# A change to a kernel

A Trainium2 kernel in raw Bass. Each change is traced through the code before it is run; then its result is given, and at the end why.

## The inputs

From the reference program:

~~~python
D_MODEL = 1024
BATCH = 1
SEQ = 512
DEPTH = 1
DEC_BATCH = 8
DEC_SEQ = 8
PAST_LEN = 4096
PAGE_SIZE = 128
POOL_WIDTH = D_MODEL
POOL_WINDOWS = (2, 4, 8, 16)
POOL_GROUPS = len(POOL_WINDOWS)
POOL_GROUP_DIM = POOL_WIDTH // POOL_GROUPS
POOL_BUF = max(POOL_WINDOWS) - 1
LRU_WIDTH = D_MODEL
LRU_HEADS = 8
LRU_HEAD_DIM = LRU_WIDTH // LRU_HEADS
CONV_WIDTH = 4
LRU_C = 8.0
N_BRANCH = 2
IN_WIDTH = POOL_WIDTH + 2 * LRU_WIDTH + N_BRANCH * D_MODEL
PEER_HEADS = 8
PEER_NKEYS = 128
PEER_EXPERTS = PEER_NKEYS * PEER_NKEYS
PEER_TOPK = 16
PEER_DKEY = 256
PEER_DHALF = PEER_DKEY // 2
PEER_BLOCK = 256
NORM_EPS = 1e-6
F32 = jnp.float32
kernel_name = "hybrid_pool_rglru_peer_adaln_step"
~~~

The reference program's inputs, by name, type and shape:

~~~text
x_prompt: float32 [1, 512, 1024]
x_sample: float32 [8, 8, 1024]
c_prompt: float32 [1, 1024]
c_sample: float32 [8, 1024]
state_pool: float32 [1, 8, 15, 1024]
state_conv: float32 [1, 8, 3, 1024]
state_lru: float32 [1, 8, 1024]
norm1: float32 [1, 1024]
norm2: float32 [1, 1024]
w_ada: float32 [1, 1024, 6144]
b_ada: float32 [1, 6144]
w_in: float32 [1, 1024, 5120]
b_gate: float32 [1, 2048]
pool_mix: float32 [1, 4, 256, 256]
pool_scale: float32 [1, 1024]
conv_w: float32 [1, 4, 1024]
conv_b: float32 [1, 1024]
w_rg: float32 [1, 8, 128, 128]
b_rg: float32 [1, 1024]
w_ig: float32 [1, 8, 128, 128]
b_ig: float32 [1, 1024]
lru_lambda: float32 [1, 1024]
w_branch_a: float32 [1, 1024, 1024]
w_branch_b: float32 [1, 1024, 1024]
w_out: float32 [1, 1024, 1024]
w_q: float32 [1, 1024, 2048]
sub_keys: float32 [1, 8, 2, 128, 128]
expert_u: float32 [1, 16384, 1024]
expert_v: float32 [1, 16384, 1024]
final_norm: float32 [1024]
~~~

## The kernel

This version passes the check below. Parts that the changes do not touch are left out, as marked.

~~~python
from contextlib import ExitStack
import concourse.bass as bass
from concourse import mybir
P = 128
D = 1024
KT = D // P
SEQ, SB, ST = 512, 8, 8
NS = SB * ST
NR = SB + 1
WINDOWS = (2, 4, 8, 16)
PB = max(WINDOWS) - 1
CW = 4
CB = CW - 1
HEADS, NKEYS, TOPK = 8, 128, 16
SLOTS = HEADS * TOPK
EPS = 1e-6
LOWEST = -3.0e38
GROUP_P = (128, 384)
GROUP_S = (NS, 0)
N_MAX = max(GROUP_P)
TILES = 5
# ... lines 22 to 28 stand in the diff
ALU, ACT, AX = mybir.AluOpType, mybir.ActivationFunctionType, mybir.AxisListType
PER = {"ada": 24, "modT": 1, "ss1": 1, "xb": 8, "rgig": 16, "yb": 8, "u": 8, "mix": 8, "mg": 16, "bb": 8,
       "ba": 8, "out": 8, "ss2": 1, "q": 16, "tok": 4, "score": 4, "g2": 2}
COLS = {"xb": 4, "u": 0, "yb": 8, "mg": 12, "bb": 0, "ba": 0, "out": 0, "q": 0}
def dense_units(g):
    units = [("norm", g, 0)]
    units += [("xb", g, b) for b in range(4)] + [("yb", g, 0), ("rgig", g, 0), ("yb", g, 1), ("yb", g, 2), ("yb", g, 3)]
    units += [("lru", g, 0)] + [("u", g, b) for b in range(4)]
    units += [("mg", g, b) for b in range(2)] + [("mix", g, 0)] + [("mg", g, b) for b in range(2, 8)]
    units += [(k, g, b) for k in ("ba", "bb", "out") for b in range(4)]
    units += [("norm", g, 1)] + [("q", g, b) for b in range(8)]
# ... lines 40 to 57 stand in the diff
    if kind == "ada":
        return [("ada", 0, i) for i in range(24)] + [("modT", 0, 0)]
    if kind == "norm":
        return [(("ss1", "ss2")[b], g, 0)]
    if kind in COLS:
        return [(kind, g, 2 * b), (kind, g, 2 * b + 1)]
    if kind in ("rgig", "mix"):
# ... lines 65 to 72 stand in the diff
PRODUCTS = [p for unit in SCHEDULE for p in products_of(unit)]
NUMBER = {p: n for n, p in enumerate(PRODUCTS)}
def nth(product):
    kind, g, i = product
    return g * PER[kind] + i + 1
def weight_blocks():
    blocks = []
    for unit in SCHEDULE:
        kind, g, b = unit
        if kind == "ada":
# ... lines 83 to 90 stand in the diff
def trunk(nc, A):
    ctx = ExitStack()
    with ctx:
        def sb(name, shape, dt=F32):
            return ctx.enter_context(nc.sbuf_tensor("t_" + name, shape, dt))
        def sem(name):
            return ctx.enter_context(nc.semaphore(name))
        CEXT = KT * (N_MAX + CB)
        UEXT = KT * (N_MAX + PB)
        NB = KT * N_MAX
# ... lines 101 to 108 left out
        def cols(name, g):
            n = GROUP_S[g] + GROUP_P[g]
            return region(name, KT * n).rearrange("p (k n) -> p k n", k=KT)
# ... lines 112 to 115 left out
        v_rows = sb("v_rows", [P, NV, D])
# ... lines 117 to 120 left out
        ident = sb("ident", [P, P])
        ident2 = sb("ident2", [P, NS])
        select = sb("select", [NR, 2, P])
        inv_count = sb("inv_count", [P, len(WINDOWS), 16])
        iota16 = sb("iota16", [P, 16])
# ... lines 126 to 136 left out
        pool_tail = sb("pool_tail", [P, KT, PB])
# ... lines 138 to 140 left out
        idx0 = sb("idx0", [P, 2, SLOTS], U32)
        gsm0 = sb("gsm0", [P, 2, SLOTS])
        step_idx = sb("step_idx", [P, 2, TOPK], U32)
# ... lines 144 to 150 stand in the diff
        state = tok0[:, 0:2, :].rearrange("p a d -> p (a d)")
        state_pool = state[:, 0:KT * SB * PB].rearrange("p (k b t) -> p k b t", k=KT, b=SB)
        s1 = KT * SB * PB
# ... lines 154 to 159 left out
        choice = region("pool", 12 * SLOTS).rearrange("p (a s) -> p a s", s=SLOTS)
        top_i = choice[:, 0:2, :].bitcast(U32).rearrange("p a (h k) -> p (a h) k", k=TOPK)
        best_j = choice[:, 2, :].bitcast(U32).rearrange("p (h k) -> p h k", k=TOPK)
        part_u = choice[:, 3:5, :].bitcast(U32)
        exps = choice[:, 5, :]
        def idx_of(t):
            return idx0[:, t, :] if t < 2 else choice[:, 4 + t, :].bitcast(U32)
        def gsm_of(t):
            return gsm0[:, t, :] if t < 2 else choice[:, 7 + t, :]
# ... lines 169 to 174 left out
        const_in, c_in, bias_in, norm_in, x_in, state_in = (sem(x) for x in (
            "const_in", "c_in", "bias_in", "norm_in", "x_in", "state_in"))
        weight_in = [sem(f"weight_in{i}") for i in range(NW)]
        ready = {k: sem(f"{k}_ready") for k in PER}
# ... lines 179 to 192 stand in the diff
        def sizes(g):
            return GROUP_S[g], GROUP_P[g], GROUP_S[g] + GROUP_P[g]
        def conv_ext(g):
            s, p, n = sizes(g)
            w = (s // ST) * (ST + CB) + p + CB
            rows = region("conv", KT * w).rearrange("p (k w) -> p k w", k=KT)
            smp = rows[:, :, 0:w - p - CB].rearrange("p k (b t) -> p k b t", t=ST + CB) if s else None
            return smp, rows[:, :, w - p - CB:w]
        def pool_ext(g):
            s, p, n = sizes(g)
            w = (s // ST) * (ST + PB) + p + PB
            rows = region("pool", KT * w).rearrange("p (k w) -> p k w", k=KT)
            smp = rows[:, :, 0:w - p - PB].rearrange("p k (b t) -> p k b t", t=ST + PB) if s else None
            return rows, smp, rows[:, :, w - p - PB:w]
        def queries(g):
            n = sizes(g)[2] + GROUP_S[g]
# ... lines 209 to 214 stand in the diff
            sp.dma_start(c_t[:, :, :], A["c_t"]).then_inc(c_in, 16)
            sp.dma_start(b_ada, A["b_ada"].broadcast_to([NR, 6 * D])).then_inc(bias_in, 16)
            def load_weights(n):
                unit, _ = BLOCKS[n]
                kind, g, b = unit
                if n >= NW:
                    last = BLOCKS[n - NW][1]
                    sp.wait_ge(ready[last[0]], nth(last))
                slot = weights[:, n % NW, :]
                if kind == "rgig":
                    dst = slot.rearrange("p (a h n) -> p a h n", a=2, h=HEADS)
# ... lines 226 to 233 stand in the diff
                else:
                    name = {"ada": "w_ada", "bb": "w_branch_b", "ba": "w_branch_a", "out": "w_out", "q": "w_q"}.get(kind, "w_in")
                    c = (COLS.get(kind, 0) + b) * WB
                    src = A[name][:, :, c:c + WB]
                    dst = slot.rearrange("p (k n) -> p k n", k=KT)
                sp.dma_start(dst, src).then_inc(weight_in[n % NW], 16)
            for n in range(len(BLOCKS)):
                load_weights(n)
                if n == 2:
                    sp.dma_start(cols("x", 0), A["x_t0"]).then_inc(x_in, 16)
# ... lines 244 to 258 left out
        def _(pool):
# ... lines 260 to 262 left out
            def fetch_step(t, i, par, number):
                nc.gpsimd.tensor_copy(step_idx[:, par, :], idx_of(t)[:, bass.ds(i * TOPK, TOPK)]).then_inc(idx_copied, 1)
                pool.wait_ge(idx_copied, number + 1)
                for rows, slots, free, landed, table in ((u_rows, NU, u_free, u_in, A["expert_u"]),
                                                         (v_rows, NV, v_free, v_in, A["expert_v"])):
                    for k in range(TOPK):
                        pool.wait_ge(free, 1)
                        pool.sem_inc(free, -1)
                        pool.indirect_dma_start(
                            out=rows[:, k % slots, :], out_offset=None, in_=table,
# ... lines 273 to 287 stand in the diff
            def begin(product):
                n = NUMBER[product]
                assert n == done[0]
                done[0] += 1
                if n >= NBANK:
                    old = PRODUCTS[n - NBANK]
                    pe.wait_ge(taken[old[0]], nth(old))
                return banks[n % NBANK]
            def block_of(unit):
                n = BLOCK_NO[unit]
                seen = sum(16 * (1 + (u[0] == "rgig")) for m, (u, _) in enumerate(BLOCKS[:n + 1]) if m % NW == n % NW)
                pe.wait_ge(weight_in[n % NW], seen)
                return weights[:, n % NW, :]
# ... lines 301 to 370 left out
            def token_rows(t):
                g = int(t >= 2)
                for i in range(4):
# ... lines 374 to 380 left out
                    for j in range(4):
                        k = 4 * (i % 2) + j
                        if t:
                            lo = first_col(t, NS)
                            tile = src[:, k, lo:lo + P]
                        else:
# ... lines 387 to 403 stand in the diff
            def open_sum(t, first):
                m = rows_of(t)
                if first:
                    pe.wait_ge(norm_in, 16)
                    if t:
                        pe.wait_ge(v_read, t)
                for j in range(2):
# ... lines 411 to 423 stand in the diff
                elif kind == "norm":
                    norm(g, b)
                elif kind in COLS:
                    columns(kind, g, b)
                elif kind == "rgig":
                    lru_gates(g)
                elif kind == "mix":
# ... lines 431 to 446 stand in the diff
                        bank = begin(("g2", g, i))
                        pe.wait_ge(taken["ada"], 24)
                        finish(nc.tensor.matmul(bank[:, 0:512], select[:, int(g > 0), :], g2_rows[:, i * 512:(i + 1) * 512], start=True, stop=True), ("g2", g, i))
        @block.scalar
        def _(act):
            for dst, name in ((vecs, "vecs"), (ident, "ident"), (ident2, "ident2"), (select, "select"), (inv_count, "inv_count"), (iota16, "iota16")):
                act.dma_start(dst[:], A[name]).then_inc(const_in, 16)
# ... lines 454 to 458 left out
            def linked(ins):
                ins.then_inc(act_self, 1)
                selfs[0] += 1
                act.wait_ge(act_self, selfs[0])
            def take(product):
                act.wait_ge(ready[product[0]], nth(product))
                return banks[NUMBER[product] % NBANK]
            def norm(g, which):
                s, p, n = sizes(g)
                x, h, sq = cols("x", g), cols("h", g), cols("pool", g)
# ... lines 469 to 475 stand in the diff
                act.wait_ge(ms_done, 2 * g + which + 1)
                nc.scalar.activation(rstd[:, 0:n], ms[:, 0:n], ACT.Sqrt).then_inc(std_done, 1)
                act.wait_ge(coef_done, 1)
# ... lines 479 to 482 left out
            def columns(kind, g, b):
                s, p, n = sizes(g)
                for c in (2 * b, 2 * b + 1):
# ... lines 486 to 489 left out
                    if kind == "xb":
                        smp, prm = conv_ext(g)
                        if c == 0 and g:
                            act.wait_ge(taken["bb"], nth(("bb", g - 1, 7)))
                        if s:
                            nc.scalar.activation(smp[:, c, :, CB:], bank[:, 0:NS].rearrange("p (b t) -> p b t", b=SB), ACT.Copy)
# ... lines 496 to 503 stand in the diff
                    elif kind == "yb":
                        nc.scalar.activation(cols("gy", g)[:, c, :], bank[:, 0:n], ACT.Gelu_apprx_tanh).then_inc(taken[kind], 1)
                    elif kind == "mg":
                        if c == 0:
                            act.wait_ge(scan_done, g + 1)
                        if c == 8:
                            act.wait_ge(pooled_done, 4 * (g + 1))
                        dst = cols(("conv", "gb")[c // 8], g)[:, c % 8, :]
                        nc.scalar.activation(dst, bank[:, 0:n], ACT.Sigmoid, bias=vec(("b_gate_a", "b_gate_b")[c // 8])[:, c % 8:c % 8 + 1]).then_inc(taken[kind], 1)
                    elif kind == "q":
# ... lines 514 to 517 left out
                        nc.scalar.activation(q[:, c, at:], bank[:, 0:n], ACT.Copy).then_inc(taken[kind], 1)
            def lru_gates(g):
                n = sizes(g)[2]
                for c in range(KT):
                    for a, (dst, bias) in enumerate((("conv", "b_rg"), ("i", "b_ig"))):
                        bank = take(("rgig", g, 2 * c + a))
                        nc.scalar.activation(cols(dst, g)[:, c, :], bank[:, 0:n], ACT.Sigmoid, bias=vec(bias)[:, c:c + 1]).then_inc(taken["rgig"], 1)
            def lru(g):
                r = cols("conv", g)
# ... lines 527 to 534 stand in the diff
                for c in range(KT):
                    bank = take(("mix", g, c))
                    if c == 0 and g == 0:
                        pass
                    nc.scalar.activation(z[:, c, :], bank[:, 0:n], ACT.Copy, scale=vec("pool_scale")[:, c:c + 1]).then_inc(taken["mix"], 1)
            def token_rows(t):
                for i in range(4):
                    bank = take(("tok", t, i))
                    if i == 0 and t == 0:
                        act.wait_ge(scan_done, 1)
                        act.wait_ge(pooled_done, 4)
                        act.wait_ge(out_done, 16 * 3)
                    if i == 0 and t == 2:
                        act.wait_ge(taken["ba"], nth(("ba", 1, 7)))
# ... lines 549 to 567 stand in the diff
                act.wait_ge(v_tile, t + 1)
                nc.scalar.activation(y, v_sum[0:m, :], ACT.Copy).then_inc(v_read, 1)
# ... lines 570 to 572 left out
                nc.scalar.activation(fin[0:m, 2:3], fin[0:m, 1:2], ACT.Sqrt).then_inc(ystd, 1)
            for kind, g, b in SCHEDULE:
# ... lines 575 to 579 left out
                elif kind in COLS:
# ... lines 581 to 584 left out
                    if kind == "mg" and (g, b) == (0, 7):
                        act.wait_ge(tails, 4)
                        act.dma_start(A["lru_s"], lru_s[:, :, :]).then_inc(out_done, 16)
                        act.dma_start(A["pool_s"], pool_s).then_inc(out_done, 16)
                elif kind == "rgig":
                    lru_gates(g)
                elif kind == "lru":
                    lru(g)
                elif kind == "mix":
# ... lines 594 to 606 stand in the diff
                        act.wait_ge(yready, 1)
                        act.dma_start(A["y_sample"], h2_rows(0)[0:NS, :]).then_inc(out_done, 16)
        @block.vector
        def _(dve):
            V = nc.vector
            steps = [0]
            counts = {}
            def link(ins):
                steps[0] += 1
                ins.then_inc(dve_step, 1)
                dve.wait_ge(dve_step, steps[0])
            def mark(ins, s, n):
                ins.then_inc(s, 1)
                dve.wait_ge(s, n)
# ... lines 621 to 648 left out
                    V.tensor_tensor(dst, bank[0:NR, 0:WB], b_ada[:, i * WB:(i + 1) * WB], ALU.add).then_inc(taken["ada"], 1)
# ... lines 650 to 659 left out
            def norm(g, which):
# ... lines 661 to 680 left out
                else:
                    dve.sem_inc(h_sample, 1)
# ... lines 683 to 693 stand in the diff
                xc = cols("xc", g)
                if g and b == 0:
                    link(V.tensor_copy(prm[:, :, 0:CB], conv_tail[:, :, :]))
                for c in (2 * b, 2 * b + 1):
                    dve.wait_ge(taken["xb"], nth(("xb", g, c)))
# ... lines 699 to 704 left out
                    for t in range(1, CW):
                        dve.wait_ge(dve_step, steps[0])
                        for out, tap in parts:
                            V.scalar_tensor_tensor(out=out, in0=tap(t), scalar=vec(f"conv_w{t}")[:, c:c + 1], in1=out, op0=ALU.mult, op1=ALU.add).then_inc(dve_step, 1)
                            steps[0] += 1
                    dve.wait_ge(dve_step, steps[0])
                    if s:
                        link(V.tensor_copy(conv_s[:, c, :, :], smp[:, c, :, ST:]))
                    V.tensor_copy(conv_tail[:, c, :], prm[:, c, p:]).then_inc(conv_done, 1)
                if b == 3:
                    dve.wait_ge(conv_done, KT * (g + 1))
# ... lines 716 to 730 stand in the diff
                    link(V.tensor_copy(bx[:, :, s], bx_first[:, :]))
                    a0, b0 = by_seq(a)[:, :, :, 0], by_seq(bx)[:, :, :, 0]
# ... lines 733 to 743 left out
                link(V.tensor_copy(lru_tail[:, :], xc[:, :, n - 1]))
                dve.sem_inc(tails, 1)
# ... lines 746 to 757 stand in the diff
                w = rows.shape[2]
                pooled = cols("i", g)
                two = slice(2 * q, 2 * q + 2)
                dve.wait_ge(taken["u"], nth(("u", g, 2 * q + 1)))
                half = 2 * w
                sums = [region("gb", NB)[:, i * half:(i + 1) * half].rearrange("p (k w) -> p k w", k=2) for i in range(2)]
                src, lag = rows[:, two, :], 1
                for level in range(q + 1):
                    dst = sums[level % 2]
                    lo = 2 * lag - 1
# ... lines 768 to 810 left out
            cand = scratch_h[:, 0:2048]
            less = scratch_gb[:, 0:2048]
            less4 = scratch_h[:, 2048:2560].rearrange("p (i n) -> p i n", i=4)
            top_v = scratch_h[:, 2560:2816].rearrange("p (h k) -> p h k", h=16)
            top_f = scratch_h[:, 2816:3072].rearrange("p (h k) -> p h k", h=16)
            best_v = scratch_gb[:, 2048:2176].rearrange("p (h k) -> p h k", h=8)
            part_f = [scratch_gb[:, 2176 + 128 * i:2304 + 128 * i] for i in range(2)]
            chosen = [scratch_gb[:, 2432 + 128 * i:2560 + 128 * i] for i in range(2)]
            sums8 = scratch_gb[:, 2688:2696]
            def batch(instructions):
                for ins in instructions:
# ... lines 822 to 833 stand in the diff
                    batch(V.max(top_v[:, h, 0:8], s[j]) for j, h in enumerate(hp))
                    batch(V.max_index(top_i[:, h, 0:8], top_v[:, h, 0:8], s[j]) for j, h in enumerate(hp))
                    batch(V.match_replace(less4[:, j, :], top_v[:, h, 0:8], s[j], LOWEST) for j, h in enumerate(hp))
# ... lines 837 to 885 stand in the diff
                    dve.wait_ge(u_in[k % NU], number * (16 * TOPK // NU) + 16 * (k // NU + 1))
                    ins = V.tensor_tensor_reduce(out=row, in0=row, in1=h2, scale=1.0, scalar=0.0, op0=ALU.mult, op1=ALU.add,
                                                 accum_out=dots[:, k:k + 1])
# ... lines 889 to 896 stand in the diff
                dve.wait_ge(v_read, t + 1)
                for i in range(2):
                    bank = take(("g2", t, i))
                    half = slice(i * 512, (i + 1) * 512)
# ... lines 901 to 910 left out
            for kind, g, b in SCHEDULE:
# ... lines 912 to 918 left out
                    lru(g)
                elif kind == "u":
# ... lines 921 to 933 stand in the diff
           "pool_s": (P, KT, SB, PB), "conv_s": (P, KT, SB, CB), "lru_s": (P, KT, SB)}
def kernel(x_prompt, x_sample, c_prompt, c_sample, state_pool, state_conv, state_lru, norm1, norm2, w_ada, b_ada,
# ... lines 936 to 943 left out
    def rows(a):
# ... lines 945 to 973 left out
    A, launched = {}, {}
# ... lines 975 to 977 left out
        A[name] = nc.dram_tensor("in_" + name, a.shape, mybir.dt.from_np(a.dtype), kind="ExternalInput").ap()
    for name, shape in OUTPUTS.items():
        A[name] = nc.dram_tensor("out_" + name, shape, F32, kind="ExternalOutput").ap()
    for name in ("w_ada", "w_in", "w_branch_a", "w_branch_b", "w_out", "w_q"):
        A[name] = A[name].rearrange("(k p) n -> p k n", p=P)
# ... lines 983 to 992 left out
~~~

## The check

Each version is built for the chip and then run in the instruction-level simulator with its race detector on. The run must end, and the outputs must be finite and agree with the reference within bounds. A version can fail by a data race, a semaphore race, a deadlock, NaN or inf, wrong values, a read of memory that it has not written, or a refusal by the build. The simulator fills memory that was never written with NaN and refuses most reads of bytes that still belong to an earlier tile.

## Change 1, to the kernel above

~~~diff
--- before.py
+++ after.py
@@ -22,7 +22,10 @@
 TILE_STEPS = (4, 8, 8, 8, 8)
 STEP0 = (0, 4, 12, 20, 28)
 WB = 256
-NW, NU, NV, ND, NBANK = 3, 4, 8, 4, 6
+NW, NU, NV, NBANK = 3, 4, 8, 6
+PAIRS = TOPK // 2
+PEELED = 3
+CHOICE_PLACES, DENSE_PLACES = 7, 32
 VEC = ("norm1", "norm2", "pool_scale", "conv_b", "b_rg", "b_ig", "lru_lambda",
        "conv_w0", "conv_w1", "conv_w2", "conv_w3", "b_gate_a", "b_gate_b")
 F32, U32 = mybir.dt.float32, mybir.dt.uint32
@@ -40,18 +43,37 @@
     return units
 def group_tiles(g):
     return (0, 1) if g == 0 else (2, 3, 4)
+def choice_units(t, z):
+    return [("keytop", t, z), ("pairtop", t, z), ("number", t, z)]
+def spread(units, places, first, last):
+    for n, unit in enumerate(units):
+        places[first + n * (last - first) // len(units)].append(unit)
 def schedule():
-    s = [("ada", 0, 0)] + dense_units(0)
-    s += [("tok", t, 0) for t in group_tiles(0)] + [("topk", t, 0) for t in group_tiles(0)]
-    rest = dense_units(1) + [("tok", t, 0) for t in group_tiles(1)]
+    s = [("ada", 0, 0)] + dense_units(0) + [("tok", t, 0) for t in group_tiles(0)] + choice_units(0, 0)
     steps = [(t, i) for t in group_tiles(0) for i in range(TILE_STEPS[t])]
+    places = [[] for _ in range(3 * len(steps))]
+    spread(choice_units(0, 1) + choice_units(1, 0) + choice_units(1, 1), places, 0, CHOICE_PLACES)
+    spread(dense_units(1), places, CHOICE_PLACES, DENSE_PLACES)
+    spread([("tok", 2, 0)] + choice_units(2, 0), places, DENSE_PLACES, len(places))
+    places[-1] += choice_units(2, 1)
+    closing = []
     for n, (t, i) in enumerate(steps):
-        s += [("step", t, i)]
-        s += [("final", t, 0)] if i == TILE_STEPS[t] - 1 else []
-        s += rest[n * len(rest) // len(steps):(n + 1) * len(rest) // len(steps)]
+        s += [("dots", t, i)] + closing + places[3 * n] + [("sums", t, (i, 0))] + places[3 * n + 1] + [("sums", t, (i, 1))]
+        s += places[3 * n + 2]
+        closing = [("final", t, 0)] if i == TILE_STEPS[t] - 1 else []
     for t in group_tiles(1):
-        s += [("topk", t, 0), ("steps", t, 0), ("final", t, 0)]
-    return s
+        after = t + 1 if t + 1 < TILES else None
+        peeled = PEELED if after else 1
+        places = [[] for _ in range(3 * peeled)]
+        if after:
+            spread([("tok", after, 0)] + choice_units(after, 0) + choice_units(after, 1), places, 0, len(places))
+        for i in range(peeled):
+            s += [("dots", t, i)] + closing + places[3 * i] + [("sums", t, (i, 0))] + places[3 * i + 1] + [("sums", t, (i, 1))]
+            s += places[3 * i + 2]
+            closing = []
+        s += [("loop", t, peeled)]
+        closing = [("final", t, 0)]
+    return s + closing
 SCHEDULE = schedule()
 def products_of(unit):
     kind, g, b = unit
@@ -65,8 +87,8 @@
         return [(kind, g, i) for i in range(PER[kind])]
     if kind in ("tok",):
         return [(kind, g, i) for i in range(4)]
-    if kind == "topk":
-        return [("score", g, i) for i in range(4)]
+    if kind == "keytop":
+        return [("score", g, i) for i in (2 * b, 2 * b + 1)]
     if kind == "final":
         return [("g2", g, i) for i in range(2)]
     return []
@@ -83,8 +105,8 @@
             blocks += [(("ada", 0, i), ("ada", 0, i)) for i in range(24)]
         elif kind in COLS or kind in ("rgig", "mix"):
             blocks.append((unit, products_of(unit)[-1]))
-        elif kind == "topk" and g in (0, 2):
-            blocks.append((("keys", int(g > 0), 0), ("score", group_tiles(int(g > 0))[-1], 3)))
+        elif kind == "keytop":
+            blocks.append((unit, products_of(unit)[-1]))
     return blocks
 BLOCKS = weight_blocks()
 BLOCK_NO = {unit: n for n, (unit, _) in enumerate(BLOCKS)}
@@ -144,7 +166,6 @@
         dots = sb("dots", [P, TOPK])
         gelus = sb("gelus", [P, TOPK])
         wts = sb("wts", [P, TOPK])
-        diag = sb("diag", [P, ND, P])
         fin = sb("fin", [P, 4])
         banks = [ctx.enter_context(nc.psum_tensor(f"bank{i}", [P, 512], F32)) for i in range(NBANK)]
         v_sum = ctx.enter_context(nc.psum_tensor("v_sum", [P, D], F32))
@@ -179,14 +200,14 @@
         taken = {k: sem(f"{k}_taken") for k in PER}
         silu_done, zeros_done, square_done, std_done, h_scaled, h_prompt, h_sample = (sem(x) for x in (
             "silu_done", "zeros_done", "square_done", "std_done", "h_scaled", "h_prompt", "h_sample"))
-        ms_done, ext_filled, conv_done, tanh_done, sqrt_done, scan_done, gy_done, pooled_done, exp_done, centered = (
-            sem(x) for x in ("ms_done", "ext_filled", "conv_done", "tanh_done", "sqrt_done", "scan_done", "gy_done",
+        ms_done, one_plus, conv_done, tanh_done, sqrt_done, scan_done, gy_done, pooled_done, exp_done, centered = (
+            sem(x) for x in ("ms_done", "one_plus", "conv_done", "tanh_done", "sqrt_done", "scan_done", "gy_done",
                              "pooled_done", "exp_done", "centered"))
         dve_step, coef_done, idx_done = sem("dve_step"), sem("coef_done"), sem("idx_done")
         u_in = [sem(f"u_in{i}") for i in range(NU)]
         v_in = [sem(f"v_in{i}") for i in range(NV)]
-        u_free, v_free, idx_copied, dots_done, gelu_done, wts_done, diag_done, v_begun = (sem(x) for x in (
-            "u_free", "v_free", "idx_copied", "dots_done", "gelu_done", "wts_done", "diag_done", "v_begun"))
+        u_free, v_free, idx_copied, dots_done, gelu_done, wts_done, scaled_done, paired_done = (sem(x) for x in (
+            "u_free", "v_free", "idx_copied", "dots_done", "gelu_done", "wts_done", "scaled_done", "paired_done"))
         v_tile, v_read, act_self, yfin, ysq, ymean, ystd, yready, tails, out_done = (sem(x) for x in (
             "v_tile", "v_read", "act_self", "yfin", "ysq", "ymean", "ystd", "yready", "tails", "out_done"))
         N_CONST, N_NORM = 6, 1
@@ -209,6 +230,8 @@
             return arena[:, place["xc"]:place["xc"] + 2 * KT * n].rearrange("p (k n) -> p k n", k=2 * KT)
         def by_seq(view):
             return view[:, :, 0:NS].rearrange("p k (b t) -> p k b t", b=SB)
+        def half_pairs(half):
+            return range(half * PAIRS // 2, (half + 1) * PAIRS // 2)
         block = ctx.enter_context(nc.Block())
         @block.sync
         def _(sp):
@@ -226,8 +249,9 @@
                     sp.dma_start(dst[:, 0], A["w_rg"]).then_inc(weight_in[n % NW], 16)
                     sp.dma_start(dst[:, 1], A["w_ig"]).then_inc(weight_in[n % NW], 16)
                     return
-                if kind == "keys":
-                    src, dst = A["keys_t"], slot
+                if kind == "keytop":
+                    half = HEADS * NKEYS
+                    src, dst = A["keys_t"][:, b * half:(b + 1) * half], slot[:, 0:half]
                 elif kind == "mix":
                     src = A["pool_mix"]
                     dst = slot.rearrange("p (g k n) -> p g k n", g=4, k=2)
@@ -273,15 +297,18 @@
                             in_offset=bass.IndirectOffsetOnAxis(ap=step_idx[:, par, k:k + 1], axis=0),
                         ).then_inc(landed[k % slots], 16)
             for kind, t, i in SCHEDULE:
-                if kind == "step":
-                    if i == 0:
-                        pool.wait_ge(idx_done, t + 1)
-                    fetch_step(t, i, i % 2, STEP0[t] + i)
-                if kind == "steps":
-                    pool.wait_ge(idx_done, t + 1)
-                    with pool.Fori(0, TILE_STEPS[t] // 2) as pair:
-                        for par in range(2):
-                            fetch_step(t, pair * 2 + par, par, pair * 2 + (STEP0[t] + par))
+                if kind == "dots":
+                    if i % (TILE_STEPS[t] // 2) == 0:
+                        pool.wait_ge(idx_done, 2 * t + 1 + 2 * i // TILE_STEPS[t])
+                    fetch_step(t, i, (STEP0[t] + i) % 2, STEP0[t] + i)
+                if kind == "loop":
+                    pool.wait_ge(idx_done, 2 * t + 2)
+                    with pool.Fori(0, (TILE_STEPS[t] - i) // 2) as pair:
+                        for j in range(2):
+                            fetch_step(t, pair * 2 + (i + j), (STEP0[t] + i + j) % 2, pair * 2 + (STEP0[t] + i + j))
+                    if (TILE_STEPS[t] - i) % 2:
+                        last = TILE_STEPS[t] - 1
+                        fetch_step(t, last, (STEP0[t] + last) % 2, STEP0[t] + last)
         @block.tensor
         def _(pe):
             done = [0]
@@ -387,17 +414,17 @@
                             tile = h_twice[:, k, :] if i < 2 else src[:, k, 0:NS]
                         ins = nc.tensor.transpose(bank[0:tile.shape[1], j * P:(j + 1) * P], tile, ident[:, :])
                     finish(ins, product)
-            def scores(t):
+            def scores(t, z):
                 g = int(t >= 2)
-                keys = block_of(("keys", g, 0)).rearrange("p (h n) -> p h n", h=2 * HEADS)
+                keys = block_of(("keytop", t, z)).rearrange("p (h n) -> p h n", h=2 * HEADS)
                 q = queries(g)
                 lo = first_col(t, P) if t else 0
                 pe.wait_ge(taken["q"], nth(("q", g, 15)))
-                for i in range(4):
+                for i in (2 * z, 2 * z + 1):
                     product = ("score", t, i)
                     bank = begin(product)
                     for j in range(4):
-                        ins = nc.tensor.matmul(bank[:, j * P:(j + 1) * P], q[:, 4 * i + j, lo:lo + P], keys[:, 4 * i + j, :], start=True, stop=True)
+                        ins = nc.tensor.matmul(bank[:, j * P:(j + 1) * P], q[:, 4 * i + j, lo:lo + P], keys[:, 4 * (i - 2 * z) + j, :], start=True, stop=True)
                     finish(ins, product)
             def rows_of(t):
                 return NS if t == 0 else P
@@ -411,13 +438,14 @@
                     ins = nc.tensor.matmul(v_sum[0:m, j * 512:(j + 1) * 512], zeros[:, 0:m], final_norm[0:1, 0:512], start=first, stop=not first)
                 if not first:
                     ins.then_inc(v_tile, 1)
-            def sum_step(t, number):
+            def sum_pairs(t, number, pairs):
                 m = rows_of(t)
-                for k in range(TOPK):
-                    pe.wait_ge(v_in[k % NV], number * (16 * TOPK // NV) + 16 * (k // NV + 1))
-                    pe.wait_ge(diag_done, number * TOPK + (k + 1))
-                    nc.tensor.matmul(v_sum[0:m, 0:512], diag[:, k % ND, 0:m], v_rows[:, k % NV, 0:512], start=False, stop=False).then_inc(v_begun, 1)
-                    nc.tensor.matmul(v_sum[0:m, 512:D], diag[:, k % ND, 0:m], v_rows[:, k % NV, 512:D], start=False, stop=False).then_inc(v_free, 1)
+                add = ident2[:, :] if t == 0 else ident[:, :]
+                for j in pairs:
+                    pe.wait_ge(paired_done, number * PAIRS + (j + 1))
+                    row = v_rows[:, (2 * j + 1) % NV, :]
+                    for half in (slice(0, 512), slice(512, D)):
+                        nc.tensor.matmul(v_sum[0:m, half], add, row[:, half], start=False, stop=False).then_inc(v_free, 1)
             for kind, g, b in SCHEDULE:
                 if kind == "ada":
                     ada()
@@ -431,16 +459,15 @@
                     mix(g)
                 elif kind == "tok":
                     token_rows(g)
-                elif kind == "topk":
-                    scores(g)
-                elif kind == "step":
-                    if b == 0:
+                elif kind == "keytop":
+                    scores(g, b)
+                elif kind == "sums":
+                    if b == (0, 0):
                         open_sum(g, True)
-                    sum_step(g, STEP0[g] + b)
-                elif kind == "steps":
-                    open_sum(g, True)
-                    with pe.Fori(0, TILE_STEPS[g]) as i:
-                        sum_step(g, i + STEP0[g])
+                    sum_pairs(g, STEP0[g] + b[0], half_pairs(b[1]))
+                elif kind == "loop":
+                    with pe.Fori(0, TILE_STEPS[g] - b) as i:
+                        sum_pairs(g, i + (STEP0[g] + b), range(PAIRS))
                 elif kind == "final":
                     open_sum(g, False)
                     for i in range(2):
@@ -469,7 +496,7 @@
                 if which == 0:
                     act.wait_ge(x_in, 16 * (g + 1))
                     if g:
-                        act.wait_ge(idx_done, 2)
+                        act.wait_ge(idx_done, 4)
                 else:
                     act.wait_ge(taken["out"], nth(("out", g, 7)))
                 nc.scalar.activation(sq, x, ACT.Square).then_inc(square_done, 1)
@@ -496,8 +523,6 @@
                         nc.scalar.activation(prm[:, c, CB:], bank[:, s:n], ACT.Copy).then_inc(taken[kind], 1)
                     elif kind == "u":
                         rows, smp, prm = pool_ext(g)
-                        if c == 0:
-                            act.wait_ge(scan_done, g + 1)
                         if s:
                             nc.scalar.activation(smp[:, c, :, PB:], bank[:, 0:NS].rearrange("p (b t) -> p b t", b=SB), ACT.Copy)
                         nc.scalar.activation(prm[:, c, PB:], bank[:, s:n], ACT.Copy).then_inc(taken[kind], 1)
@@ -527,8 +552,8 @@
                 act.wait_ge(taken["rgig"], nth(("rgig", g, 15)))
                 for c in range(KT):
                     nc.scalar.activation(r[:, c, :], r[:, c, :], ACT.Tanh, scale=sp4[:, c:c + 1]).then_inc(tanh_done, 1)
-                act.wait_ge(tanh_done, KT * (g + 1))
-                nc.scalar.activation(cols("pool", g), r, ACT.Sqrt).then_inc(sqrt_done, 1)
+                act.wait_ge(one_plus, g + 1)
+                nc.scalar.activation(r, r, ACT.Sqrt).then_inc(sqrt_done, 1)
             def mix(g):
                 n = sizes(g)[2]
                 z = cols("pool", g)
@@ -549,19 +574,19 @@
                     dst = (h2_rows, x1_rows)[i // 2](t)
                     m = NS if t == 0 and i >= 2 else P
                     nc.scalar.activation(dst[0:m, (i % 2) * 512:(i % 2 + 1) * 512], bank[0:m, :], ACT.Copy).then_inc(taken["tok"], 1)
-            def softmax_exp(t):
-                act.wait_ge(centered, t + 2)
+            def softmax_exp(t, z):
+                act.wait_ge(centered, 2 * t + z + 2)
                 nc.scalar.activation(exps, exps, ACT.Exp).then_inc(exp_done, 1)
-            def diagonals(t, number, first):
-                m = NS if t == 0 else P
+            def gelu(number):
                 act.wait_ge(dots_done, number + 1)
                 nc.scalar.activation(gelus[:, :], dots[:, :], ACT.Gelu_apprx_tanh).then_inc(gelu_done, 1)
                 act.wait_ge(wts_done, number + 1)
-                for k in range(TOPK):
-                    if not (first and k < ND):
-                        act.wait_ge(v_begun, number * TOPK + (k + 2 - ND))
-                    src = ident2[:, :] if t == 0 else ident[:, :]
-                    nc.scalar.activation(diag[:, k % ND, 0:m], src, ACT.Copy, scale=wts[:, k:k + 1]).then_inc(diag_done, 1)
+            def scale_pairs(number, pairs):
+                for j in pairs:
+                    k = 2 * j + 1
+                    row = v_rows[:, k % NV, :]
+                    act.wait_ge(v_in[k % NV], number * (16 * TOPK // NV) + 16 * (k // NV + 1))
+                    nc.scalar.activation(row, row, ACT.Copy, scale=wts[:, k:k + 1]).then_inc(scaled_done, 1)
             def final(t):
                 m = NS if t == 0 else P
                 y = h2_rows(t)[0:m, :]
@@ -594,13 +619,16 @@
                     mix(g)
                 elif kind == "tok":
                     token_rows(g)
-                elif kind == "topk":
-                    softmax_exp(g)
-                elif kind == "step":
-                    diagonals(g, STEP0[g] + b, STEP0[g] + b == 0)
-                elif kind == "steps":
-                    with act.Fori(0, TILE_STEPS[g]) as i:
-                        diagonals(g, i + STEP0[g], False)
+                elif kind == "number":
+                    softmax_exp(g, b)
+                elif kind == "sums":
+                    if b[1] == 0:
+                        gelu(STEP0[g] + b[0])
+                    scale_pairs(STEP0[g] + b[0], half_pairs(b[1]))
+                elif kind == "loop":
+                    with act.Fori(0, TILE_STEPS[g] - b) as i:
+                        gelu(i + (STEP0[g] + b))
+                        scale_pairs(i + (STEP0[g] + b), range(PAIRS))
                 elif kind == "final":
                     final(g)
                     if g == 0:
@@ -683,11 +711,15 @@
                 if which == 0:
                     smp, prm = conv_ext(g)
                     rows, psmp, pprm = pool_ext(g)
-                    if g == 0:
+                    if g:
+                        link(V.tensor_copy(pprm[:, :, 0:PB], pool_tail[:, :, :]))
+                    else:
                         dve.wait_ge(state_in, 48)
                         dve.wait_ge(ready["modT"], 1)
                         link(V.tensor_copy(smp[:, :, :, 0:CB], state_conv))
                         link(V.memset(prm[:, :, 0:CB], 0.0))
+                        link(V.tensor_copy(psmp[:, :, :, 0:PB], state_pool))
+                        link(V.memset(pprm[:, :, 0:PB], 0.0))
             def conv(g, b):
                 s, p, n = sizes(g)
                 smp, prm = conv_ext(g)
@@ -716,15 +748,16 @@
                     dve.sem_inc(tails, 1)
             def lru(g):
                 s, p, n = sizes(g)
-                a, bx, xc, root, rc = cols("conv", g), cols("i", g), cols("xc", g), cols("pool", g), cols("gb", g)
+                a, bx, xc, rc = cols("conv", g), cols("i", g), cols("xc", g), cols("gb", g)
                 dve.wait_ge(taken["rgig"], nth(("rgig", g, 15)))
                 link(V.tensor_tensor(bx, bx, xc, ALU.mult))
                 if g == 0:
                     link(V.tensor_copy(bx_first[:, :], bx[:, :, s]))
+                dve.wait_ge(tanh_done, KT * (g + 1))
+                mark(V.tensor_scalar_add(rc, a, 1.0), one_plus, g + 1)
+                link(V.reciprocal(rc, rc))
                 dve.wait_ge(sqrt_done, g + 1)
-                link(V.tensor_scalar_add(rc, a, 1.0))
-                link(V.reciprocal(rc, rc))
-                link(V.scalar_tensor_tensor(out=bx, in0=bx, scalar=2.0, in1=root, op0=ALU.mult, op1=ALU.mult))
+                link(V.scalar_tensor_tensor(out=bx, in0=bx, scalar=2.0, in1=a, op0=ALU.mult, op1=ALU.mult))
                 link(V.tensor_tensor(bx, bx, rc, ALU.mult))
                 link(V.tensor_scalar(a, rc, 2.0, -1.0, ALU.mult, ALU.add))
                 if g == 0:
@@ -746,12 +779,6 @@
                 dve.sem_inc(scan_done, 1)
                 dve.wait_ge(taken["yb"], nth(("yb", g, 7)))
                 V.tensor_tensor(cols("gy", g), cols("gy", g), xc, ALU.mult).then_inc(gy_done, 1)
-                rows, smp, prm = pool_ext(g)
-                if g == 0:
-                    link(V.tensor_copy(smp[:, :, :, 0:PB], state_pool))
-                    link(V.memset(prm[:, :, 0:PB], 0.0))
-                else:
-                    link(V.tensor_copy(prm[:, :, 0:PB], pool_tail[:, :, :]))
             def pooling(g, q):
                 s, p, n = sizes(g)
                 rows, smp, prm = pool_ext(g)
@@ -822,12 +849,10 @@
                     ins.then_inc(dve_step, 1)
                     steps[0] += 1
                 dve.wait_ge(dve_step, steps[0])
-            def topk(t):
-                if t == 0:
-                    dve.wait_ge(ready["tok"], nth(("tok", 1, 3)))
-                if t == 2:
-                    dve.wait_ge(ready["tok"], nth(("tok", 4, 3)))
-                for i in range(4):
+            def key_tops(t, z):
+                if z == 0 and t in (0, 2):
+                    dve.wait_ge(ready["tok"], nth(("tok", 1 if t == 0 else 2, 3)))
+                for i in (2 * z, 2 * z + 1):
                     bank = take(("score", t, i))
                     s = [bank[:, j * P:(j + 1) * P] for j in range(4)]
                     hp = range(4 * i, 4 * i + 4)
@@ -837,49 +862,61 @@
                     dve.sem_inc(taken["score"], 1)
                     batch(V.max(top_v[:, h, 8:16], less4[:, j, :]) for j, h in enumerate(hp))
                     batch(V.max_index(top_i[:, h, 8:16], top_v[:, h, 8:16], less4[:, j, :]) for j, h in enumerate(hp))
-                halves = top_v.rearrange("p (h a) k -> p h a k", a=2)
-                first = halves[:, :, 0, :].rearrange("p h (k o) -> p h k o", o=1).broadcast_to([P, 8, 16, 16])
-                second = halves[:, :, 1, :].rearrange("p h (o k) -> p h o k", o=1).broadcast_to([P, 8, 16, 16])
-                grid = cand.rearrange("p (h k m) -> p h k m", h=8, k=16)
-                grid2 = less.rearrange("p (h k m) -> p h k m", h=8, k=16)
-                link(V.tensor_tensor(grid, first, second, ALU.add))
-                c = [cand[:, 256 * h:256 * h + 256] for h in range(8)]
-                l = [less[:, 256 * h:256 * h + 256] for h in range(8)]
-                batch(V.max(best_v[:, h, 0:8], c[h]) for h in range(8))
-                batch(V.max_index(best_j[:, h, 0:8], best_v[:, h, 0:8], c[h]) for h in range(8))
-                batch(V.match_replace(l[h], best_v[:, h, 0:8], c[h], LOWEST) for h in range(8))
-                batch(V.max(best_v[:, h, 8:16], l[h]) for h in range(8))
-                batch(V.max_index(best_j[:, h, 8:16], best_v[:, h, 8:16], l[h]) for h in range(8))
-                top = best_v[:, :, 0:1].broadcast_to([P, 8, 16])
-                e3 = exps.rearrange("p (h k) -> p h k", h=8)
+            H4 = HEADS // 2
+            def grid_of(x):
+                return x[:, 0:H4 * TOPK * TOPK].rearrange("p (h k m) -> p h k m", h=H4, k=TOPK)
+            def down(x):
+                return x.rearrange("p h (k o) -> p h k o", o=1).broadcast_to([P, H4, TOPK, TOPK])
+            def across(x):
+                return x.rearrange("p h (o k) -> p h o k", o=1).broadcast_to([P, H4, TOPK, TOPK])
+            def pair_tops(t, z):
+                halves = top_v.rearrange("p (h a) k -> p h a k", a=2)[:, z * H4:(z + 1) * H4]
+                link(V.tensor_tensor(grid_of(cand), down(halves[:, :, 0, :]), across(halves[:, :, 1, :]), ALU.add))
+                c = [cand[:, 256 * h:256 * h + 256] for h in range(H4)]
+                l = [less[:, 256 * h:256 * h + 256] for h in range(H4)]
+                v = [best_v[:, z * H4 + h, :] for h in range(H4)]
+                j = [best_j[:, z * H4 + h, :] for h in range(H4)]
+                batch(V.max(v[h][:, 0:8], c[h]) for h in range(H4))
+                batch(V.max_index(j[h][:, 0:8], v[h][:, 0:8], c[h]) for h in range(H4))
+                batch(V.match_replace(l[h], v[h][:, 0:8], c[h], LOWEST) for h in range(H4))
+                batch(V.max(v[h][:, 8:16], l[h]) for h in range(H4))
+                batch(V.max_index(j[h][:, 8:16], v[h][:, 8:16], l[h]) for h in range(H4))
+            def numbers(t, z):
+                mine = slice(z * H4 * TOPK, (z + 1) * H4 * TOPK)
+                heads = slice(z * H4, (z + 1) * H4)
+                top = best_v[:, heads, 0:1].broadcast_to([P, H4, TOPK])
+                e3 = exps[:, mine].rearrange("p (h k) -> p h k", h=H4)
+                V.tensor_tensor(e3, best_v[:, heads, :], top, ALU.subtract).then_inc(centered, 1)
+                bj = choice[:, 2, mine].bitcast(U32)
+                tops = top_f.rearrange("p (h a) k -> p h a k", a=2)[:, heads]
+                batch([V.tensor_scalar(part_u[:, 0, mine], bj, 4, None, ALU.logical_shift_right),
+                       V.tensor_scalar(part_u[:, 1, mine], bj, 15, None, ALU.bitwise_and),
+                       V.tensor_copy(top_f[:, 2 * z * H4:2 * (z + 1) * H4, :], top_i[:, 2 * z * H4:2 * (z + 1) * H4, :])])
+                batch([V.tensor_copy(part_f[a][:, mine], part_u[:, a, mine]) for a in range(2)])
+                count = iota16[:, :].rearrange("p (h k m) -> p h k m", h=1, k=1).broadcast_to([P, H4, TOPK, TOPK])
+                for a in range(2):
+                    want = down(part_f[a][:, mine].rearrange("p (h k) -> p h k", h=H4))
+                    link(V.tensor_tensor(grid_of(cand), count, want, ALU.is_equal))
+                    link(V.tensor_tensor(grid_of(less), grid_of(cand), across(tops[:, :, a, :]), ALU.mult))
+                    link(V.reduce_sum(chosen[a][:, mine].rearrange("p (h k) -> p h k", h=H4), grid_of(less), axis=AX.X))
+                first, second = (chosen[a][:, mine] for a in range(2))
+                link(V.scalar_tensor_tensor(out=first, in0=first, scalar=float(NKEYS), in1=second, op0=ALU.mult, op1=ALU.add))
+                dve.wait_ge(exp_done, 2 * t + z + 2)
+                link(V.reduce_sum(sums8[:, heads], e3, axis=AX.X))
+                link(V.reciprocal(sums8[:, heads], sums8[:, heads]))
+                inv = sums8[:, heads].rearrange("p (h o) -> p h o", o=1).broadcast_to([P, H4, TOPK])
                 if t:
-                    dve.wait_ge(idx_done, t)
-                V.tensor_tensor(e3, best_v, top, ALU.subtract).then_inc(centered, 1)
-                bj = choice[:, 2, :].bitcast(U32)
-                batch([V.tensor_scalar(part_u[:, 0, :], bj, 4, None, ALU.logical_shift_right),
-                       V.tensor_scalar(part_u[:, 1, :], bj, 15, None, ALU.bitwise_and),
-                       V.tensor_copy(top_f, top_i[:, :, :])])
-                batch([V.tensor_copy(part_f[a], part_u[:, a, :]) for a in range(2)])
-                tops = top_f.rearrange("p (h a) k -> p h a k", a=2)
-                for a in range(2):
-                    want = part_f[a].rearrange("p (h k o) -> p h k o", h=8, o=1).broadcast_to([P, 8, 16, 16])
-                    numbers = iota16[:, :].rearrange("p (h k m) -> p h k m", h=1, k=1).broadcast_to([P, 8, 16, 16])
-                    values = tops[:, :, a, :].rearrange("p h (o k) -> p h o k", o=1).broadcast_to([P, 8, 16, 16])
-                    link(V.tensor_tensor(grid, numbers, want, ALU.is_equal))
-                    link(V.tensor_tensor(grid2, grid, values, ALU.mult))
-                    link(V.reduce_sum(chosen[a].rearrange("p (h k) -> p h k", h=8), grid2, axis=AX.X))
-                link(V.scalar_tensor_tensor(out=chosen[0], in0=chosen[0], scalar=float(NKEYS), in1=chosen[1], op0=ALU.mult, op1=ALU.add))
-                link(V.tensor_copy(idx_of(t), chosen[0]))
-                dve.wait_ge(exp_done, t + 2)
-                link(V.reduce_sum(sums8, e3, axis=AX.X))
-                link(V.reciprocal(sums8, sums8))
-                inv = sums8.rearrange("p (h o) -> p h o", o=1).broadcast_to([P, 8, 16])
-                link(V.tensor_tensor(gsm_of(t).rearrange("p (h k) -> p h k", h=8), e3, inv, ALU.mult))
-                if t == 0:
-                    batch([V.tensor_copy(idx0[NS:P, 0, 0:64], idx0[NS:P, 0, 64:128]),
-                           V.tensor_copy(gsm0[NS:P, 0, 0:64], gsm0[NS:P, 0, 64:128])])
+                    batch([V.tensor_copy(idx_of(t)[:, mine], first),
+                           V.tensor_tensor(gsm_of(t)[:, mine].rearrange("p (h k) -> p h k", h=H4), e3, inv, ALU.mult)])
+                else:
+                    link(V.tensor_tensor(e3, e3, inv, ALU.mult))
+                    steps2 = slice(z * 2 * TOPK, (z + 1) * 2 * TOPK)
+                    for odd, rows in ((0, slice(0, NS)), (1, slice(NS, P))):
+                        batch([V.tensor_copy(dst[rows, 0, steps2].rearrange("p (h k) -> p h k", h=2),
+                                             src.rearrange("p (h a k) -> p h a k", a=2, k=TOPK)[rows, :, odd, :])
+                               for dst, src in ((idx0, first), (gsm0, exps[:, mine]))])
                 dve.sem_inc(idx_done, 1)
-            def dot_step(t, i, number):
+            def dots_of(t, number):
                 h2 = h2_rows(t)
                 for k in range(TOPK):
                     row = u_rows[:, k % NU, :]
@@ -889,8 +926,16 @@
                     ins.then_inc(u_free if k < TOPK - 1 else dots_done, 1)
                 dve.wait_ge(dots_done, number + 1)
                 dve.sem_inc(u_free, 1)
+            def weigh(t, i, number):
                 dve.wait_ge(gelu_done, number + 1)
-                V.tensor_tensor(wts[:, :], gelus[:, :], gsm_of(t)[:, bass.ds(i * TOPK, TOPK)], ALU.mult).then_inc(wts_done, 1)
+                mark(V.tensor_tensor(wts[:, :], gelus[:, :], gsm_of(t)[:, bass.ds(i * TOPK, TOPK)], ALU.mult), wts_done, number + 1)
+            def add_pairs(number, pairs):
+                for j in pairs:
+                    k = 2 * j
+                    one, two = v_rows[:, k % NV, :], v_rows[:, (k + 1) % NV, :]
+                    dve.wait_ge(v_in[k % NV], number * (16 * TOPK // NV) + 16 * (k // NV + 1))
+                    dve.wait_ge(scaled_done, number * PAIRS + (j + 1))
+                    V.scalar_tensor_tensor(out=two, in0=one, scalar=wts[:, k:k + 1], in1=two, op0=ALU.mult, op1=ALU.add).then_inc(paired_done, 1)
             def final(t):
                 m = NS if t == 0 else P
                 y, x1 = h2_rows(t)[0:m, :], x1_rows(t)[0:m, :]
@@ -921,13 +966,23 @@
                     pooling(g, b)
                 elif kind in ("ba", "bb", "out"):
                     gated(kind, g, b)
-                elif kind == "topk":
-                    topk(g)
-                elif kind == "step":
-                    dot_step(g, b, STEP0[g] + b)
-                elif kind == "steps":
-                    with dve.Fori(0, TILE_STEPS[g]) as i:
-                        dot_step(g, i, i + STEP0[g])
+                elif kind == "keytop":
+                    key_tops(g, b)
+                elif kind == "pairtop":
+                    pair_tops(g, b)
+                elif kind == "number":
+                    numbers(g, b)
+                elif kind == "dots":
+                    dots_of(g, STEP0[g] + b)
+                elif kind == "sums":
+                    if b[1] == 0:
+                        weigh(g, b[0], STEP0[g] + b[0])
+                    add_pairs(STEP0[g] + b[0], half_pairs(b[1]))
+                elif kind == "loop":
+                    with dve.Fori(0, TILE_STEPS[g] - b) as i:
+                        dots_of(g, i + (STEP0[g] + b))
+                        weigh(g, i + b, i + (STEP0[g] + b))
+                        add_pairs(i + (STEP0[g] + b), range(PAIRS))
                 elif kind == "final":
                     final(g)
 OUTPUTS = {"y_prompt": (SEQ, D), "y_sample": (NS, D), "pool_p": (P, KT, PB), "conv_p": (P, KT, CB), "lru_p": (P, KT),
~~~

### Trace

1. Hunks in order.
   - Constants: `ND` goes; `PAIRS` 8, `PEELED` 3 and the place counts arrive.
   - Schedule: `topk` becomes `keytop`/`pairtop`/`number` by half z. `step` becomes `dots` and two `sums`. `tok` 3 and 4 move into the tiles before them.
   - Products and weight blocks: score banks and a key block per (t, z).
   - `diag` goes; semaphores `one_plus`, `scaled_done`, `paired_done` arrive.
   - SP: half of `keys_t` into `slot[:, 0:half]`.
   - Pool: idx waits by half, peeled fetches, odd loop tail.
   - PE: `scores(t, z)`, and `sum_pairs` on `v_sum`.
   - ACT: idx wait 4, no scan wait for `u`, in-place Sqrt, `scale_pairs`.
   - DVE: pool padding moved into `norm`, lru order, split choice, `weigh`, `add_pairs`.

2. Value rows: can a slot be refilled while still read? Pair 0 uses slots 0 and 1. ACT waits `v_in[1]` at 16, scales row 1 in place and increments `scaled_done`. DVE waits `v_in[0]` at 16 and `scaled_done` at 1, writes row 1 and increments `paired_done`. PE waits for 1 and issues two matmuls, each with `.then_inc(v_free, 1)`. The first increment releases slot 0, whose only reader finished before `paired_done`. The second releases slot 1 after both matmuls, since the Trainium skill (TensorE) states that matmuls complete in program order. Pair 4 reuses slots 0 and 1 with `v_in` at 32; the next step begins at number*32+16. Closed. Pair 7 uses slots 6 and 7.

3. `dots`, `gelus`, `wts`: DVE overwrites `wts` only after its previous `add_pairs` waited for all eight `scaled_done` counts, so ACT's reads are over. `gelu_done` precedes the next `dots`; `wts_done` precedes the next `gelus`. `mark` covers DVE's own read of `wts`. Closed.

4. Fetch counts: t=0 waits idx 1 at i=0 and 2 at i=2. t=1 waits 3 and 4; t=2 waits 5, then 6 before the loop. Tile 2 peels steps 0 to 2, loops twice over pairs (3 to 6) and fetches 7 at the tail. Tile 4 peels one, loops three pairs and adds a tail. The units for (0, 1) land at places 0, 0 and 1, before `dots(0, 2)`. All nine early units fall below place 7, before `dots(1, 4)`. No cycle appears here.

5. Key block: `slot[:, 0:1024]` holds eight heads' keys; PE indexes `4*(i-2*z)+j`, 0 to 7. Only written columns are read.

6. lru: DVE waits `tanh_done`, reads `a` into `rc`, marks `one_plus`; ACT then takes Sqrt in place; DVE waits `sqrt_done`. The former root buffer in `pool` is no longer needed, so padding can be put there in `norm`. `u` writes other columns than the padding. Closed on the printed lines; the order against readers of `sq` is in left-out lines.

7. Softmax: `nc.scalar.activation(exps, exps, ACT.Exp)` covers both halves though only half z has been centred. Is the other half unwritten at t=0? `exps` is columns 640 to 767 of the `pool` region, and `norm(0, 1)` wrote `sq` over KT*192 = 1536 columns there. It is written, and being squares it overflows only past about 88, which ordinary activations do not reach. DVE overwrites that half after waiting `exp_done`. Later calls exponentiate values of bounded size. Closed as far as printed.

8. Tile 0 index layout: z writes columns 32z to 32z+31; lower partitions take the even head of each pair, upper partitions the odd head. Four steps of 16 cover eight heads. `ident2` adds the two partition halves. Shapes agree: each copy is 64 by 2 by 16.

9. Scratch lifetime is the remaining place. `cand`, `less4`, `top_v`, `top_f` occupy `scratch_h[:, 0:3072]`. For g=1, `cols("h", 1)` is KT*384 = 3072 columns, the same as `NB`. The definition of `scratch_h` is left out; its name, its size and the waits point to the `h` region. ACT's `norm` for g=1 waits until choice is over (`idx_done`, formerly 2, now 4) before it touches `pool`, which also precedes the new `h`.

10. The old code held tile 2's choice back with `ready["tok"], nth(("tok", 4, 3))`, so every transpose of group 1 was over before the first scratch write. The new line waits `nth(("tok", 1 if t == 0 else 2, 3))`, that is only tok 2. Are tok 3 and tok 4 already transposed? The schedule says no: `spread([("tok", after, 0)] + ...)` puts tok 3 inside tile 2, after `choice_units(2, 0)` and `(2, 1)`, and tok 4 inside tile 3. Group 0 stays safe: tok 0 and 1 both precede its choice.

11. Does another copy of h2 serve tok 3? `norm` names its output `cols("h", g)` and `h_twice` serves only t=0; for t>0 the tile is `src[:, k, lo:lo + P]`, with the choice of `src` left out. No printed line copies group 1's h2 elsewhere. So `pair_tops(2, z)` and `numbers(2, z)` overwrite the columns that tok 3 and 4 still have to read.

12. Are the accesses at least ordered? Near tok 3 the product order is tok(2, 0..3), score(2, 0..3), g2(1, 0..1), tok(3, 0). With six banks, `begin(("tok", 3, 0))` waits only for score(2, 0) to be taken. The `paired_done` waits reach only to the end of `sums(1, (7, 1))`, which DVE issues before `choice_units(2, 1)`. Nothing printed makes PE wait for `pair_tops(2, 1)` or `numbers(2, 1)`, whose `link(V.tensor_tensor(grid_of(cand), ...))` writes `scratch_h`. PE's transpose read is unordered with DVE's writes; even where ordered, earlier scratch has replaced h2.

13. x1 and `q` are not hit: x stays in `x`, `q` in `xc` and `gy`. `h2_rows(2..4)` coexisted before, and DVE's `exp_done` wait follows ACT's `token_rows` on the same queue.

14. Weighing: the pair pipeline, counts and lru order close. The fault is the shortened tok wait combined with late tok 3 and 4 transposes, which rests on `scratch_h` being the `h` region. The overwritten h2 would give wrong values, but the race detector meets the unordered DVE write and PE read first. Forecast: a data race.

Verdict before the run: it fails with a data race (chance of passing: 27 in 100).

### Result

The version produced NaN or inf.

~~~text
NonfiniteError: dt.float32@t_arena_set+19096:[[24720, 128], [1, 128]]_acted has 21 nonfinite elements, 0.128173828125%
~~~

## Trying a fix

The message names a 128 by 128 result `acted` in the arena; 21 of 16384 elements is its 0.128 percent. That shape fits `exps`, on which `softmax_exp` runs `ACT.Exp` in full. The change made `numbers(t, z)` centre only 64 columns before each call, so at (0, 0) columns 64 to 127 likely still hold squares from `norm(0, 1)`; above about 88 they overflow. Step 7 closed this on a wrong assumption about size. The repair must exponentiate only half z, which `centered` has released; clearing the rest would merely hide it. The same halving loosened another hold: steps 9 to 12 show tiles 3 and 4 transposed after tile 2's choice, with `scratch_h` likely over their h2. Their `tok` units and the wait must precede that choice.

~~~diff
--- before.py
+++ after.py
@@ -55,5 +55,5 @@
     spread(choice_units(0, 1) + choice_units(1, 0) + choice_units(1, 1), places, 0, CHOICE_PLACES)
     spread(dense_units(1), places, CHOICE_PLACES, DENSE_PLACES)
-    spread([("tok", 2, 0)] + choice_units(2, 0), places, DENSE_PLACES, len(places))
+    spread([("tok", u, 0) for u in group_tiles(1)] + choice_units(2, 0), places, DENSE_PLACES, len(places))
     places[-1] += choice_units(2, 1)
     closing = []
@@ -67,5 +67,5 @@
         places = [[] for _ in range(3 * peeled)]
         if after:
-            spread([("tok", after, 0)] + choice_units(after, 0) + choice_units(after, 1), places, 0, len(places))
+            spread(choice_units(after, 0) + choice_units(after, 1), places, 0, len(places))
         for i in range(peeled):
             s += [("dots", t, i)] + closing + places[3 * i] + [("sums", t, (i, 0))] + places[3 * i + 1] + [("sums", t, (i, 1))]
@@ -576,6 +576,7 @@
                     nc.scalar.activation(dst[0:m, (i % 2) * 512:(i % 2 + 1) * 512], bank[0:m, :], ACT.Copy).then_inc(taken["tok"], 1)
             def softmax_exp(t, z):
+                mine = exps[:, z * SLOTS // 2:(z + 1) * SLOTS // 2]
                 act.wait_ge(centered, 2 * t + z + 2)
-                nc.scalar.activation(exps, exps, ACT.Exp).then_inc(exp_done, 1)
+                nc.scalar.activation(mine, mine, ACT.Exp).then_inc(exp_done, 1)
             def gelu(number):
                 act.wait_ge(dots_done, number + 1)
@@ -852,5 +853,5 @@
             def key_tops(t, z):
                 if z == 0 and t in (0, 2):
-                    dve.wait_ge(ready["tok"], nth(("tok", 1 if t == 0 else 2, 3)))
+                    dve.wait_ge(ready["tok"], nth(("tok", 1 if t == 0 else 4, 3)))
                 for i in (2 * z, 2 * z + 1):
                     bank = take(("score", t, i))
~~~

Each Exp now touches only differences at or below zero, so it cannot overflow, and `exp_done` still counts one per half. The three `tok` units finish before the first write of tile 2's scratch, as in the kernel before the change, and product order stays the same on every engine. The risk is that tiles 2 to 4 now receive their rows before `final(1)`, in places set by left-out lines, or that a later race was hidden. A pass is likelier than not. Chance of passing: 66 in 100.

The patched version passed the check.

The run confirms that the version with all four hunks passes in the simulator; it was not run on a chip. The half-row Exp cures the non-finite output. The `tok` hunks, untested alone, rest on a guess that `scratch_h` is the `h` region, and give up transposing tiles 3 and 4 inside tiles 2 and 3. "The same halving loosened another hold" is wrong: the later `tok` units and the shortened wait did. Tile 2's rows already came before `final(1)`.

## Why change 1 failed

The rule that decides is the check's own: a non-finite function result of an `nc.scalar.activation` (`acted` in the message) is refused, whether or not the value is used later. Before the change one subtraction centred the whole row, which protected the whole-row Exp. By the printed lines a chip would likely not be harmed by this fault: the stale half is overwritten by its own centring, or was already consumed, before any use (not run).

The trace in hindsight. Step 7 asked the right question and closed it falsely: "being squares it overflows only past about 88, which ordinary activations do not reach". The 88 bounds the square, so an entry of about 9.4 is enough, and no printed line bounds x after the residual. "Later calls exponentiate values of bounded size" is not shown either: `norm` for g=1 writes `cols("pool", g)` again before `("number", 2, 0)`. Setting `exps[:, mine]` beside the two bare `exps` operands shows the mismatch.

Step 14 ranked the race first, although every Exp of tiles 0 and 1 comes earlier in the schedule than tok 3. As step 14 itself says, the suspicion rests on `scratch_h` being the `h` region, which is likely but not printed, and no run shows that race. The bank count in step 12 is right. Step 5's indices are right too, but its "eight heads' keys" are eight key sets of four heads, two for each head, as `h=2 * HEADS` and `H4 = HEADS // 2` show. The patched version does not have this suspected fault: it places all of group 1's tok units before tile 2's choice and waits for tok 4.

To carry over. When a step is split into halves, compare the slice that each engine writes with the slice that the next engine still processes. If an Exp covers an uncentred remainder, bound the older contents against about 88 rather than call them ordinary.
